# A change to a kernel

A Trainium2 kernel in raw Bass. Each change is traced through the code before it is run; then its result is given, and at the end why.

## The inputs

From the reference program:

~~~python
D_MODEL = 2048
BATCH = 1
SEQ = 256
DEPTH = 1
CHUNK = 64
H_A = 8
DK_A = 128
DV_A = 128
D_A = H_A * DK_A
H_B = 8
DH_B = 128
D_B = H_B * DH_B
N_PAST_CHUNKS = 8
BAND = N_PAST_CHUNKS + 1
REL_FUTURE = CHUNK - 1
REL_PAST = 2 * CHUNK - 1
N_REL = REL_FUTURE + REL_PAST + 1
D_FF = -(-8 * D_MODEL // (3 * 256)) * 256
N_IN = 4 * D_A + 3 * D_B + 2 * D_MODEL
EPS = 1e-6
N_MIXERS = 3
EXPAND = 2
D_INNER = EXPAND * D_MODEL
CHUNK_2 = 128
A_GROUPS = 8
A_GROUP_DIM = D_INNER // A_GROUPS
B_GROUPS = 8
B_GROUP_DIM = D_INNER // B_GROUPS
POOL_WINDOWS = (2, 4, 8, 16)
C_GROUPS = len(POOL_WINDOWS)
C_GROUP_DIM = D_INNER // C_GROUPS
_drawn_inputs = setup_inputs
def setup_inputs(seed=0):
    out = dict(first_inputs(seed))
    for name, value in second_inputs(seed + 1).items():
        if name != "x":
            out[name + "_2"] = value
    return out
def setup_inputs(seed=0):
    import zlib
    import numpy as np
    out = dict(_drawn_inputs(seed))
    spreads = {}
    factors = {'b_gate': 8.0,
     'norm_mix': 5.113,
     'norm_ffn': 15.246,
     'hgrn_lb_logits': 2.679,
     'hgrn_out_gain': 7.382,
     'q_gain': 8.0,
     'k_gain': 8.0,
     'rel_bias': 22.373,
     'a_v_gain_2': 59.624,
     'a_norm_2': 8.0,
     'a_b_s_2': 8.0}
    for name, (base, spread) in spreads.items():
        noise = np.random.default_rng([zlib.crc32(name.encode()), seed]).standard_normal(out[name].shape)
        drawn = base * np.exp(spread * noise) if base else spread * noise
        out[name] = __import__('jax').numpy.asarray(drawn.astype(out[name].dtype))
    for name, factor in factors.items():
        out[name] = (out[name] * factor).astype(out[name].dtype)
    return out
~~~

## The kernel

This version passes the check below. Parts that the changes do not touch are left out, as marked.

~~~python
from contextlib import ExitStack
import concourse.bass as bass
from concourse import mybir
ALU = mybir.AluOpType
ACT = mybir.ActivationFunctionType
F32 = mybir.dt.float32
F32R = mybir.dt.float32r
AX_X = mybir.AxisListType.X
P = 128
T = 256
TB = T // P
D = 2048
# ... lines 13 to 27 left out
NB = 512
UK = 2
RING = 4
LEVELS = 8
MASKED = 7
EXT = 384
MIXED = (2, 4, 6)
MIXED_FIRST = (4, 6)
MIXED_OUT = ((4, 8, 12, 16), (10, 14, 18))
# ... lines 37 to 42 stand in the diff
        self.first, self.stride = first, stride
        self.operand = operand
        self.pair = 2 * self.units
        assert self.pair % RING == 0
    def place(self, j):
        return (j // 2, j % 2) if self.form == "D" else (j % self.units, j // self.units)
class Chain:
    def __init__(self, eng, sem):
        self.eng, self.sem, self.base, self.step, self.at = eng, sem, 0, 0, 0
# ... lines 52 to 62 left out
def build(nc, x, w_in, b_gate, norm_mix, norm_ffn, lb_logits, out_gain, q_gain, k_gain, rel_bias,
# ... lines 64 to 66 left out
    with ctx:
# ... lines 68 to 79 left out
        raw = new("raw", [RING, UK, NB])
        w_hi = new("w_hi", [RING, UK, NB], F32R)
        w_lo = new("w_lo", [RING, UK, NB], F32R)
# ... lines 83 to 107 left out
        ax_two = at("ax_two", [UK, T], shared + 56 * KB)
# ... lines 109 to 116 left out
        a_two = at("a_two", [UK, T], shared + 56 * KB)
# ... lines 118 to 122 left out
        ff_hi = at("ff_hi", [PLACES, UK, T], a_at + 8 * KB, F32R)
        ff_lo = at("ff_lo", [PLACES, UK, T], a_at + 24 * KB, F32R)
# ... lines 125 to 127 left out
        y_hi = at("y_hi", [RING, UK, T], shared + 60 * KB, F32R)
        y_lo = at("y_lo", [RING, UK, T], shared + 68 * KB, F32R)
# ... lines 130 to 157 left out
        small = new("small", [64])
# ... lines 159 to 167 left out
        eps_c, gq_c = small[:, 0:1], small[:, 1:2]
        ssx, rx = small[:, 2:4], small[:, 4:6]
        mneg, psum_, rsum = small[:, 6:8], small[:, 8:10], small[:, 10:12]
        rv, rf = small[:, 12:14], small[:, 14:16]
        ssv = small[:, 16:32].rearrange("p (b g) -> p b g", b=TB)
        ssf = small[:, 32:40].rearrange("p (b g) -> p b g", b=TB)
        head_scale = small[:, 32:40]
        tot = small[:, 40:42]
        mpos = small[:, 42:44]
        ssx2 = small[:, 16:20].rearrange("p (b c) -> p b c", b=TB)
        r_tok = small[:, 44:46]
        head_sq = small[:, 16:16 + TB * H]
        r_x = at("r_x", [1, T], total_at)
        gp = ctx.enter_context(nc.psum_tensor("gp", [P, 2, 2, NB], F32))
        mx = ctx.enter_context(nc.psum_tensor("mx", [P, 4, NB], F32))
        turn_a, turn_b = mx[:, 2:4].rearrange("p a n -> p (a n)"), mx[:, 2:4].rearrange("p a (c t) -> p (a c) t", c=2)
        ext = nc.dram_tensor("ext", [H, EXT], F32, kind="Internal").ap()
        hankel = nc.dram_tensor("hankel", [H, P, T], F32, kind="Internal").ap()
        def sem(name):
            return ctx.enter_context(nc.semaphore(name))
# ... lines 188 to 193 stand in the diff
        op_ready = sem("op_ready")
        tile_turned = sem("tile_turned")
        tile_hi = sem("tile_hi")
        y_ready = sem("y_ready")
        scale_ready = sem("scale_ready")
        s_summed = sem("s_summed")
        s_hi_ready = sem("s_hi_ready")
# ... lines 201 to 211 left out
        z_done = sem("z_done")
# ... lines 213 to 296 left out
        S = [
            Segment(w_in, "T", 2, D, (0, NB), 2 * NB, a_op),
            Segment(w_in, "N", 1, D, (2 * DM, 2 * DM + NB), 2 * NB, a_op),
            Segment(w_in, "D", 1, D, (6 * DM, 6 * DM + NB), 2 * NB, a_op),
            Segment(w_in, "N", 1, D, (3 * DM, 3 * DM + NB), 2 * NB, a_op),
            Segment(w_in, "N", 2, D, (4 * DM, 4 * DM + NB), 2 * NB, a_op),
# ... lines 303 to 313 left out
        QF, IV, AV, G_IN, QK, GATES, PROJ_A, PROJ_B, OUT, FFN_IN, FFN_OUT, V_IN, UG_IN, Y_FIRST, Y_LAST = range(len(S))
        unit0, block0 = [0], [0]
        for s in S:
            unit0.append(unit0[-1] + s.steps * s.pair)
            block0.append(block0[-1] + s.steps * 2)
        OPS = {QF: DT, PROJ_A: H, PROJ_B: H, OUT: DT, FFN_IN: DT, V_IN: DT}
        ALONE = (QF, OUT, FFN_IN, V_IN)
# ... lines 321 to 325 left out
        TURN_M, TURN_H2, TURN_FF, TURN_H3, TURN_Y = 0, 4, 8, 8 + S[FFN_IN].steps, 12 + S[FFN_IN].steps
# ... lines 327 to 339 left out
        def mixed(k, i):
            if k == AV:
                return MIXED
            if k == FFN_OUT:
# ... lines 344 to 350 left out
        for k in (AV, FFN_IN, FFN_OUT, V_IN, UG_IN, Y_FIRST):
# ... lines 352 to 361 left out
        def tiles_ahead(k, i, j):
            ends_soon = isinstance(i, int) and i == S[k].steps - 1 and j >= S[k].pair - RING
            n = (j + RING) % S[k].pair
            if k == Y_LAST and not ends_soon:
                return Y_LAST, n % S[k].units * UK, j % RING
            if k == Y_FIRST and ends_soon:
                return Y_LAST, n * UK, j % RING
            if (k == Y_FIRST or k == UG_IN and ends_soon) and n % 2 == 0:
                return Y_FIRST, n // 2 * UK, n // 2 % PLACES
            if (k == FFN_OUT and not ends_soon or k == FFN_IN and ends_soon) and n % 2 == 0:
                return FFN_OUT, n // 2 * UK, place_of(i if k == FFN_OUT and j + RING == n else (i + 1) * (k == FFN_OUT), n // 2)
            return None
        def place_of(i, u):
# ... lines 375 to 380 stand in the diff
        block = ctx.enter_context(nc.Block())
        @block.sync
        def _(sp):
            def load_x(q):
                cols = slice(q * NB, (q + 1) * NB)
                for b in range(TB):
                    sp.dma_start(x_tok[:, b, cols], x[b * P:(b + 1) * P, cols]).then_inc(x_in[q], 16)
            load_x(0)
            def load(k, i):
                s = S[k]
                for j in range(s.pair):
                    if (k, i) == (0, 0) and j in (2, 4):
                        load_x(j // 2)
                        if j == 4:
# ... lines 395 to 400 stand in the diff
                    src = src.rearrange("(k p) n -> p k n", p=P)
                    if (k, i, j) == (0, 0, 0):
                        sp.dma_start(raw[:, 0, 0], src[:, 0]).then_inc(first_in, 16)
                        sp.dma_start(raw[:, 0, 1], src[:, 1]).then_inc(raw_in[0], 16)
                        continue
                    sp.dma_start(raw[:, j % RING], src).then_inc(raw_in[j % RING], 16)
            load(0, 0)
            with sp.Fori(1, S[0].steps) as i:
                load(0, i)
# ... lines 410 to 415 stand in the diff
            for n, (b, rows, count, cols) in enumerate(((0, rows_v, 1, slice(0, D // 2)), (0, rows_v, 2, slice(D // 2, D)),
                                                        (1, rows_v, 3, LAST_V), (1, rows_a, 1, LAST_A), (1, rows_v, 4, LAST_N))):
                sp.wait_ge(rows, count)
                sp.dma_start(out[b * P:(b + 1) * P, cols], x_tok[:, b, cols]).then_inc(out_done, 16)
            sp.wait_ge(out_done, 16 * 5)
        @block.gpsimd
        def _(pool):
            own = Chain(pool, gp_self)
# ... lines 424 to 479 left out
            pool.wait_ge(val_ready, 2)
            with pool.Fori(0, H) as h:
                pool.wait_ge(s_done, h + 1)
                pool.wait_ge(qk_copied, 8)
                pool.tensor_copy(q_head[:], g_a[:, 1, bass.ds(h, 1)].rearrange("p a t -> p (a t)")).then_inc(head_ready, 1)
                pool.wait_ge(exp_done, h + 1)
                pool.dma_start(hank[:], hankel[bass.ds(h, 1)].rearrange("a p t -> p (a t)")).then_inc(hank_in, 16)
# ... lines 487 to 492 stand in the diff
            with pool.Fori(0, G) as g:
                pool.wait_ge(sv_done, g + 1)
                pool.tensor_copy(v_one[:], v_g[:, bass.ds(g, 1)].rearrange("p a b n -> p (a b) n")).then_inc(v_one_in, 1)
            pool.wait_ge(unit_used, unit0[Y_FIRST])
            pool.dma_start(gain_fin[:, 0], final_norm.partition_broadcast(P)).then_inc(gain_in, 16)
# ... lines 498 to 507 stand in the diff
                        act.wait_ge(tile_hi, TURN_FF + (t + 1) // 4 + 1)
                    else:
                        act.wait_ge(y_ready, (t + 1) // 4 + 1)
                    act.activation(S[k].operand[0][:, place], (ff if k == FFN_OUT else y_all)[:, t:t + UK], ACT.Copy)
# ... lines 512 to 518 stand in the diff
                    if not (last and j >= s.pair - RING):
                        ahead(k, i, j)
                    if j % s.units == s.units - 1 and not (last and j == s.pair - 1):
                        b = j // s.units
                        act.wait_ge(unit_used, after(k, i, j + 1))
                        evac(i, b)
                    if mid is not None:
                        mid(i, j)
            def run(k, evac, per=0, final=False, mid=None, begin=0, end=None):
                steps = (S[k].steps if end is None else end) - final
# ... lines 529 to 541 left out
            act.activation(small[:, 62:63], eps_c, ACT.Copy)
            act.wait_ge(vec_ready, 1)
            def x_hi(g):
                act.wait_ge(turned, g + 1)
                for m in (2 * g, 2 * g + 1):
                    ins = act.activation(a_hi[:, m], mx[:, g % 4, (m % 2) * T:(m % 2 + 1) * T], ACT.Copy, scale=col(GAIN_MIX + m))
# ... lines 548 to 550 left out
            act.activation(w_hi[:, 0, 0], raw[:, 0, 0], ACT.Copy).then_inc(first_hi, 1)
            act.wait_ge(raw_in[0], 16)
            act.activation(w_hi[:, 0, 1], raw[:, 0, 1], ACT.Copy).then_inc(hi_ready, 1)
            x_hi(1)
            split(1, 16, None)
            x_hi(2)
            x_hi(3)
            split(2, 16, None)
            split(3, 16, None)
            act.sem_inc(o_copied, 1)
            act.sem_inc(exp_done, 1)
            def rms(dst, src, dim):
                return act.activation(dst, src, ACT.Sqrt, scale=1.0 / dim, bias=eps_c[0:dst.shape[0]])
            def x_squares(c):
# ... lines 565 to 568 left out
                act.sem_inc(x_squared, 1)
# ... lines 570 to 581 left out
            def x_sums_hi(i, j):
                if j in X_SUMS:
                    n = X_SUMS.index(j)
                    act.wait_ge(sx_summed, n + 1)
                    act.activation(sx_hi[:, n], sx_sum[:], ACT.Copy).then_inc(sx_hi_ready, 1)
            run(QF, none, mid=x_root, end=1)
# ... lines 588 to 606 left out
            def double_ahead(k, i, j):
                u, half = (j + RING) // 2, j % 2
                if u in mixed(k, i) and half == 1:
                    n = mixed(k, i).index(u)
# ... lines 611 to 614 left out
                    act.activation(t_of(k)[1][:], t_of(k)[0][:], ACT.Copy).then_inc(t_hi_ready, 1)
                    if k in (FFN_OUT, Y_FIRST):
                        act.wait_ge(sf_summed, sums_made(k, i, n))
                        act.activation(sf_hi[:], sf_sum[:], ACT.Copy).then_inc(sf_hi_ready, 1)
                else:
                    ahead(k, i, j)
            def parts(k, i):
                act.wait_ge(unit_used, after(k, i, last_unit(k, i) + 1))
                if not (isinstance(i, int) and dbl(k, i) == 0):
                    act.wait_ge(parts_read, dbl(k, i))
                act.activation(c_of(k)[:, 0], mx[:, 0], ACT.Copy)
                act.activation(c_of(k)[:, 1], mx[:, 1], ACT.Copy).then_inc(parts_copied, 1)
# ... lines 627 to 640 left out
            def second_out(i, half):
# ... lines 642 to 644 left out
                act.sem_inc(val_ready, 1)
                if half == 1:
                    act.sem_inc(parts_read, 1)
# ... lines 648 to 651 left out
            def cross_copy(h):
                act.wait_ge(prod_done, h * 3 + 4)
                act.wait_ge(pv_done, h + 1)
                act.activation(p_t[:, P:2 * P], mx[:, 3, 0:P], ACT.Copy).then_inc(cross_copied, 1)
            def out_copy(h):
                act.wait_ge(pv_done, h + 2)
                act.activation(q_a[:, h], mx[:, 3, T:2 * T], ACT.Copy).then_inc(o_copied, 1)
# ... lines 659 to 675 left out
            def qk_copy(n, r):
                act.wait_ge(qk_turned, 2 * n + r + 1)
                h0 = 4 * (n % 2) + 2 * r
                act.activation(g_a[:, 1 + n // 2, h0:h0 + 2].rearrange("p a t -> p (a t)"), mx[:, 2], ACT.Copy,
                               scale=(gq_c, vec[:, 1, K_GAIN:K_GAIN + 1])[n // 2]).then_inc(qk_copied, 1)
# ... lines 681 to 730 left out
            def attention(i, j):
# ... lines 732 to 737 left out
                if u == 2:
                    act.wait_ge(pt_done, h + 1)
                    act.activation(p_t[:], mx[:, 1, 0:3 * P], ACT.Copy).then_inc(pt_copied, 1)
                if u == 3:
                    act.wait_ge(pv_done, h + (H + 2))
                    act.activation(g_a[:, 1, bass.ds(h, 1)].rearrange("p a t -> p (a t)"), mx[:, 3, T:2 * T], ACT.Copy).then_inc(o_copied, 1)
# ... lines 744 to 748 left out
            act.wait_ge(unit_used, unit0[PROJ_A])
            act.wait_ge(o_copied, 2 * H + 1)
            for c in range(2):
                act.activation(a_hi[:, 4 * c:4 * c + 4], q_b[:, 4 * c:4 * c + 4], ACT.Copy).then_inc(op_hi, 4)
# ... lines 753 to 758 left out
            def merged_hi(n):
                act.wait_ge(tile_turned, TURN_M + n + 1)
                act.activation(m_hi[:, 4 * n:4 * n + 4], turn_b, ACT.Copy).then_inc(tile_hi, 1)
# ... lines 762 to 773 left out
            def squares(n):
# ... lines 775 to 778 left out
                if n == 3:
                    act.sem_inc(sq_ready, 1)
            def stat_hi(n, turn, gain):
# ... lines 782 to 784 left out
                if n:
                    act.wait_ge(op_ready, op0[FFN_IN if turn == TURN_H2 else V_IN] + 4 * n)
# ... lines 787 to 789 left out
            def mixed_hi(n, turn):
                act.wait_ge(s_summed, n + (3 if turn == TURN_H3 else 0))
                act.activation(s_hi[:, n - 1], s_sum[:], ACT.Copy).then_inc(s_hi_ready, 1)
            def residual(k, turn, gain):
# ... lines 794 to 796 left out
                def mid(i, j):
                    units = S[k].units
                    n = 2 * i + j // units - 1
                    if k == OUT and (i, j) == (0, 1):
                        merged_hi(3)
                    if j % units == 1 and n >= 0:
                        squares(n)
                    if j % units == 2 and n >= 0:
                        stat_hi(n, turn, gain)
                    if j % units == 5 and n >= 1:
                        mixed_hi(n, turn)
# ... lines 808 to 824 left out
            def ff_copy(i):
                act.wait_ge(tile_turned, i + (TURN_FF + 1))
                act.activation(ff[:, bass.ds(i * 4, 4)].rearrange("p a t -> p (a t)"), turn_a, ACT.Copy).then_inc(tile_hi, 1)
# ... lines 828 to 841 left out
            def rows_hi(n, j):
                if j == 0:
                    scaled_rows(FFN_OUT, n // 2, 0)
                if j == 1:
                    stat_hi(n, TURN_H3, GAIN_A)
                    scaled_rows(FFN_OUT, n // 2, 1)
# ... lines 848 to 856 left out
            def fo_first(i, j):
                if j == 3:
                    ff_copy(S[FFN_IN].steps - 1)
            def fo_second(i, j):
                rows_hi(0, j - 1)
            double_step(FFN_OUT, 0, None, fo_first)
            double_step(FFN_OUT, 1, None, fo_second)
            def v_first(i, j):
# ... lines 865 to 870 left out
                if j == 2:
                    act.wait_ge(ws_turned, 1)
                    act.activation(ws_t[:, 1].rearrange("p g n -> p (g n)"), mx[:, 0:2].rearrange("p a n -> p (a n)"),
                                   ACT.Copy).then_inc(ws_copied, 1)
            def v_out(i, half):
                dst = [v_g[:, bass.ds(i * 2 + half, 1), t].rearrange("p a n -> p (a n)") for t in range(TB)]
                for t, c in enumerate(((0, 3), (2, 1))[half]):
                    own.link(act.activation(dst[t], c_part[:, c], ACT.Gelu_apprx_tanh, scale=r_tok[:, t:t + 1]))
                if half == 1:
                    act.sem_inc(parts_read, 1)
# ... lines 881 to 891 left out
            act.sem_inc(sums, 1)
            def ug(i, half):
                for t, c in enumerate(((0, 3), (2, 1))[half]):
                    ins = act.activation(c_part[:, c], c_part[:, c], (ACT.Gelu_apprx_tanh, ACT.Silu)[half],
                                         scale=r_tok[:, t:t + 1])
                if half == 1:
                    ins.then_inc(ug_acted, 1)
            def sv_copy(g):
# ... lines 900 to 902 left out
                for c in range(4):
                    ins = act.activation(y_one[:, c], mx[:, c // 2, (c % 2) * T:(c % 2 + 1) * T], ACT.Copy,
                                         scale=vec[:, 0, bass.ds(g * 4 + (V_GAIN + c), 1)])
                ins.then_inc(sv_copied, 1)
            def w_copy(g):
                act.wait_ge(tile_turned, g + (TURN_Y + 1))
                act.activation(w_turned.rearrange("p a t -> p (a t)"), turn_a, ACT.Copy).then_inc(tile_hi, 1)
# ... lines 910 to 935 left out
            def block_squares(n):
                fin_square(n, 0)
                own.link(fin_square(n, 1))
                act.sem_inc(fin_squared, 1)
# ... lines 940 to 944 left out
            step(Y_LAST, 0, last_squares, last=True, mid=y_last)
            for t in range(TB):
                own.link(fin_square(3, t))
                act.sem_inc(fin_squared, 1)
                act.wait_ge(sums2, 4 + t)
                rms(rf[:, t:t + 1], tot[:, t:t + 1], D).then_inc(rstd_ready, 1)
            act.wait_ge(scale_ready, 3)
            act.activation(x_tok[:, 1, LAST_A], x_tok[:, 1, LAST_A], ACT.Copy, scale=rf[:, 1:2]).then_inc(rows_a, 1)
# ... lines 953 to 960 stand in the diff
                    hi, lo = S[k].operand
                    dve.tensor_tensor(lo[:, place], src, hi[:, place].bitcast(F32), ALU.subtract)
                dve.tensor_tensor(w_lo[:, slot], raw[:, slot], w_hi[:, slot], ALU.subtract).then_inc(lo_ready, 1)
            def ends(k, i, j):
                return k == OUT and (i, j) == (S[k].steps - 1, S[k].pair - 1)
            def step(k, i, evac, last=False, mid=None):
                s = S[k]
                for j in range(s.pair):
                    if not (last and j >= s.pair - RING):
                        if ends(k, i, j):
                            dve.wait_ge(unit_used, after(k, i, j + 1))
                            evac(i, 1)
                        split(j % RING, after(k, i, RING + j + 1), tiles_ahead(k, i, j))
                    if j % s.units == s.units - 1 and not ends(k, i, j) and not (last and j == s.pair - 1):
                        b = j // s.units
                        dve.wait_ge(unit_used, after(k, i, j + 1))
# ... lines 977 to 979 left out
            def run(k, evac, per=0, final=False, mid=None, begin=0, end=None):
                steps = (S[k].steps if end is None else end) - final
# ... lines 982 to 992 left out
            dve.memset(small[:, 0:1], EPS).then_inc(warm, 1)
            dve.memset(ones[:], 1.0).then_inc(warm, 1)
            dve.memset(gp[:, 0, 0, 0:1], 0.0).then_inc(bank_free[0], 1)
            dve.memset(gp[:, 1, 0, 0:1], 0.0).then_inc(bank_free[1], 1)
            dve.wait_ge(vec_t, 1)
            dve.tensor_copy(vec[:, 0, 0:DT], gp[:, 1, 0, 0:DT]).then_inc(vec_ready, 1)
# ... lines 999 to 1007 left out
            dve.tensor_tensor(w_lo[:, 0, 0], raw[:, 0, 0], w_hi[:, 0, 0], ALU.subtract).then_inc(first_lo, 1)
            dve.wait_ge(hi_ready, 1)
            dve.tensor_tensor(w_lo[:, 0, 1], raw[:, 0, 1], w_hi[:, 0, 1], ALU.subtract).then_inc(lo_ready, 1)
            x_lo(1)
            split(1, 2)
            x_lo(2)
            x_lo(3)
            split(2, 3)
            split(3, 4)
            dve.sem_inc(p_ready, 1)
            def scaled(dst, b, factors):
                dve.tensor_tensor(dst, gp[:, b].rearrange("p a (c t) -> p (a c) t", c=2), factors[:].broadcast_to([P, 4, T]),
                                  ALU.mult).then_inc(bank_free[b], 1)
            def channel_vectors():
# ... lines 1022 to 1026 left out
                dve.tensor_copy(vec[:, 0, DT:ROWS0], gp[:, 1, 0, DT:ROWS0])
                own.link(dve.tensor_copy(vec[:, 1, 0:ROWS1], gp[:, 1, 1, 0:ROWS1]))
                own.link(dve.tensor_scalar(gq_c, vec[:, 1, Q_GAIN:Q_GAIN + 1], DH ** -0.5, None, ALU.mult))
                dve.sem_inc(vec_ready, 1)
# ... lines 1031 to 1034 left out
            def bounds():
                dve.wait_ge(lb_exp, 1)
                own.link(dve.tensor_tensor(lbw[:, 0], lbw[:, 2], lbw[:, 3], ALU.add))
                own.link(dve.reciprocal(lbw[:, 1], lbw[:, 0]))
                own.link(dve.tensor_tensor(lbw[:, 4], lbw[:, 2], lbw[:, 1], ALU.mult))
                own.link(dve.tensor_scalar(lbw[:, 5], lbw[:, 4], -1.0, 1.0, ALU.mult, ALU.add))
            def x_inverse_(i, j):
# ... lines 1042 to 1044 left out
                if j == 5:
                    dve.wait_ge(x_squared, 2)
                    dve.tensor_reduce(ssx, ssx2, AX_X, ALU.add).then_inc(x_summed, 1)
# ... lines 1048 to 1051 left out
                if j == 6:
                    dve.wait_ge(x_rooted, 1)
                    own.link(dve.reciprocal(rx, rx))
                    own.link(dve.tensor_scalar(mpos, ssx, 1.0 / D, EPS, ALU.mult, ALU.add))
                    own.link(dve.tensor_tensor(mneg, rx, rx, ALU.mult))
                    own.link(dve.tensor_tensor(mneg, mneg, mpos, ALU.mult))
                    own.link(dve.tensor_scalar(mneg, mneg, -0.5, 1.5, ALU.mult, ALU.add))
# ... lines 1059 to 1071 left out
            run(QF, qf_first, mid=x_inverse_, end=1)
            def x_sums(i, j):
                if j in X_SUMS:
                    n = X_SUMS.index(j)
                    two = slice(UK * MIXED[n], UK * MIXED[n] + UK)
                    own.link(dve.tensor_tensor(ax_two[:], a_hi[:, two].bitcast(F32), a_lo[:, two].bitcast(F32), ALU.add))
                    a11, a21, a12, a22 = ax_two[:, 0, 0:P], ax_two[:, 0, P:T], ax_two[:, 1, 0:P], ax_two[:, 1, P:T]
                    own.link(dve.tensor_tensor(sx_sum[:, 0], a21, a22, ALU.add))
# ... lines 1080 to 1082 left out
                    dve.sem_inc(sx_summed, 1)
                if j - 1 in X_SUMS:
                    n = X_SUMS.index(j - 1)
                    dve.wait_ge(sx_hi_ready, n + 1)
                    own.link(dve.tensor_tensor(sx_lo[:, n], sx_sum[:], sx_hi[:, n].bitcast(F32), ALU.subtract))
                    dve.sem_inc(sx_ready, 1)
            run(QF, qf_out, mid=x_sums, begin=1)
            def decays(h, buf, part_):
# ... lines 1091 to 1103 left out
                if part_ == 1:
# ... lines 1105 to 1107 left out
                    dve.tensor_scalar(z[:, c3:T], scan[:, c3:T], scan[:, c3 - 1:c3], None, ALU.add)
                    own.link(dve.tensor_scalar(z[:, 0:c1], scan[:, 0:c1], scan[:, c1 - 1:c1], -1.0, ALU.subtract, ALU.mult))
                    dve.tensor_scalar(z[:, 0:c1], z[:, 0:c1], scan[:, c2 - 1:c2], None, ALU.add).then_inc(z_ready, 1)
            def sums_within(h):
                lf = f_a[:, bass.ds(h, 1)].rearrange("p a t -> p (a t)")
                for c in range(T // CHUNK):
                    c0, c1 = c * CHUNK, (c + 1) * CHUNK
                    ins = dve.tensor_tensor_scan(scan[:, c0:c1], ones[:, 0:CHUNK], lf[:, c0:c1], 0.0, ALU.mult, ALU.add)
                own.link(ins)
            def scores(h, b):
# ... lines 1118 to 1123 left out
                own.link(dve.tensor_reduce(dst, masked[:].rearrange("p l t -> p t l"), AX_X, ALU.add))
                dve.tensor_tensor(dst[0:CHUNK, CHUNK:P], dst[0:CHUNK, CHUNK:P],
                                  part8[0:CHUNK, MASKED * P:MASKED * P + CHUNK], ALU.add).then_inc(p_ready, 1)
            def weight_sums(k, i, n, j):
                slots = (j % RING, (j + 1) % RING)
                for q, slot in enumerate(slots):
                    use = (unit0[k] + RING + j + q) // RING + 1
                    dve.wait_ge(raw_in[slot], i * (16 * S[k].pair // RING) + 16 * use)
                if not (isinstance(i, int) and pairs(k, i, n) == 0):
                    dve.wait_ge(t_lo_ready, pairs(k, i, n))
                if k in (FFN_OUT, Y_FIRST):
                    if k == FFN_OUT:
# ... lines 1136 to 1138 left out
                    t = mixed(k, i)[n] * UK
                    f = ff if k == FFN_OUT else y_all
                    a11, a21, a12, a22 = f[:, t, 0:P], f[:, t, P:T], f[:, t + 1, 0:P], f[:, t + 1, P:T]
                    own.link(dve.tensor_tensor(sf_sum[:, 0], a21, a22, ALU.add))
                    dve.tensor_tensor(sf_sum[:, 2], a11, a21, ALU.subtract)
                    own.link(dve.tensor_tensor(sf_sum[:, 1], sf_sum[:, 0], a11, ALU.subtract))
                    dve.tensor_tensor(sf_sum[:, 3], a12, sf_sum[:, 1], ALU.subtract).then_inc(sf_summed, 1)
                (b11, b21), (b12, b22) = [[raw[:, slot, kk] for kk in range(UK)] for slot in slots]
                own.link(dve.tensor_tensor(t_of(k)[0][:, 0], b22, b12, ALU.subtract))
                dve.tensor_tensor(b12, b12, b11, ALU.subtract)
                own.link(dve.tensor_tensor(t_of(k)[0][:, 1], b11, t_of(k)[0][:, 0], ALU.add))
                dve.tensor_tensor(t_of(k)[0][:, 2], b21, t_of(k)[0][:, 1], ALU.subtract).then_inc(t_summed, 1)
            def double_ahead(k, i, j):
# ... lines 1152 to 1158 stand in the diff
                    if k in (FFN_OUT, Y_FIRST):
                        dve.wait_ge(sf_hi_ready, sums_made(k, i, mixed(k, i).index(u)))
                        dve.tensor_tensor(sf_lo[:], sf_sum[:], sf_hi[:].bitcast(F32), ALU.subtract).then_inc(sf_ready, 1)
            def parts(k, i):
                dve.wait_ge(parts_copied, dbl(k, i) + 1)
                dve.wait_ge(t_used, pairs(k, i, len(mixed(k, i))))
                own.link(dve.tensor_tensor(c_of(k)[:, 2], mx[:, 2], c_of(k)[:, 0], ALU.add))
                own.link(dve.tensor_tensor(c_of(k)[:, 3], mx[:, 3], c_of(k)[:, 2], ALU.add))
                own.link(dve.tensor_tensor(c_of(k)[:, 2], c_of(k)[:, 2], c_of(k)[:, 1], ALU.add))
                dve.tensor_tensor(c_of(k)[:, 1], c_of(k)[:, 3], c_of(k)[:, 1], ALU.add).then_inc(parts_added, 1)
            def whole(k, i, half):
                for m in range(TB):
                    if m == 0:
                        dve.wait_ge(z_done, 2 * dbl(k, i) + (half + 1))
                    else:
                        dve.wait_ge(unit_used, after(k, i, S[k].pair - 1 + half))
# ... lines 1175 to 1177 left out
                    ins = dve.tensor_tensor(c_of(k)[:, c], gp[:, half, m], c_of(k)[:, c], ALU.add)
                ins.then_inc(bank_free[half], 1)
            def rows_with_parts(k, i):
                for half in range(2):
                    for m in range(TB):
                        dve.wait_ge(parts_added, dbl(k, i) + 1)
                        xn = x_tok[:, m, (2 * i + half) * NB:(2 * i + half + 1) * NB]
                        ins = dve.tensor_tensor(xn, c_part[:, ((0, 2), (3, 1))[m][half]], xn, ALU.add)
                own.link(ins)
                dve.sem_inc(parts_read, 1)
            def rows_whole(k, i, half):
                for m in range(TB):
                    if m == 0:
                        dve.wait_ge(z_done, 2 * dbl(k, i) + (half + 1))
                    else:
                        dve.wait_ge(unit_used, after(k, i, S[k].pair - 1 + half))
                    xn = x_tok[:, m, (2 * i + half) * NB:(2 * i + half + 1) * NB]
                    ins = dve.tensor_tensor(xn, gp[:, half, m], xn, ALU.add)
                    if k == Y_FIRST:
                        own.link(ins)
                        dve.sem_inc(evac_v, 1)
                if k == Y_FIRST:
                    dve.sem_inc(bank_free[half], 1)
                else:
                    ins.then_inc(bank_free[half], 1)
            def double_step(k, i, head, mid):
                for j in range(S[k].pair):
                    if j == 0 and not (isinstance(i, int) and i == 0):
                        head(i - 1)
                    if j == last_unit(k, i):
                        parts(k, i)
                        if k in (FFN_OUT, Y_FIRST):
                            rows_with_parts(k, i)
                    sooner = k == FFN_IN and isinstance(i, int) and i == S[k].steps - 1
                    if j in (S[k].pair - 3, S[k].pair - 1 - sooner):
                        half = 0 if j == S[k].pair - 3 else 1
                        if k in (FFN_OUT, Y_FIRST):
# ... lines 1215 to 1219 left out
            def double_loop(k, begin, end, head, mid):
                with dve.Fori(begin, end) as i:
                    own.enter(i - begin, 2 * len(MIXED) + 3)
                    double_step(k, i, head, mid)
                    own.leave(end - begin)
            def no_mid(i, j):
                pass
            def hgrn_first(i, j):
                if j == 1:
                    dve.wait_ge(sig_ready, 2)
                    for h in range(H):
                        ins = dve.tensor_scalar(f_a[:, h], f_a[:, h], lbw[:, 5, h:h + 1], lbw[:, 4, h:h + 1], ALU.mult, ALU.add)
                    own.link(ins)
                if j == 2:
                    own.link(dve.tensor_scalar(keys[:], f_a, -1.0, 1.0, ALU.mult, ALU.add))
# ... lines 1235 to 1258 left out
            def qk_sums(i, b):
                dve.wait_ge(qk_squared, 2 * i + b + 1)
                dve.tensor_reduce(head_scale, by_head(qk_tok[:]), AX_X, ALU.add).then_inc(qk_summed, 1)
# ... lines 1262 to 1282 left out
            def norms(i, j):
                if j == 1:
                    dve.wait_ge(sq_ready, 1)
                    dve.tensor_reduce(head_sq, wide[:].rearrange("p a (t d) -> p (a t) d", d=DH), AX_X, ALU.add).then_inc(ms_done, 1)
# ... lines 1287 to 1334 left out
            def proj_a(i, b):
                ga = gate_block(i, b)
                dve.tensor_tensor(ga, gp[:, b], ga, ALU.mult).then_inc(bank_free[b], 1)
            def proj_b(i, b):
                ga, gb = gate_block(i, b), gate_block(i + 2, b)
                own.link(dve.tensor_tensor(gb, gp[:, b], gb, ALU.mult))
                dve.sem_inc(bank_free[b], 1)
                own.link(dve.tensor_tensor(ga, ga, gb, ALU.add))
                dve.sem_inc(evac_v, 1)
# ... lines 1344 to 1373 left out
            def residual(k, turn, gain):
# ... lines 1375 to 1380 left out
                def mid(i, j):
                    units = S[k].units
                    n = 2 * i + j // units - 1
                    if k == OUT and (i, j) == (0, 2):
                        merged_lo(3)
                    if j % units == 3 and n >= 0:
                        stat_lo(n, turn, gain)
                    if j % units == 6 and n >= 1:
                        mixed_lo(n, turn)
                return evac, mid
            def mean_square(r):
                dve.wait_ge(sq_ready, 2 + r)
                own.link(dve.tensor_reduce(tot, ssf, AX_X, ALU.add))
                dve.sem_inc(sums2, 1)
# ... lines 1395 to 1411 left out
            def product(i):
                dve.wait_ge(silu_made, i + 1)
                dve.wait_ge(tile_turned, i + TURN_FF)
                dve.wait_ge(bank_free[1], freed(FFN_IN, i + 1))
# ... lines 1416 to 1450 left out
            def ug_first(i, j):
                if j == 3:
                    dve.wait_ge(sums, 1)
                    own.link(dve.tensor_reduce(tot, ssv, AX_X, ALU.add))
                    dve.sem_inc(sums2, 1)
# ... lines 1456 to 1485 left out
            def fin(i, b):
                for t in range(TB):
                    xf = x_tok[:, t, (2 + b) * NB:(3 + b) * NB]
                    own.link(dve.tensor_tensor(xf, gp[:, b, t], xf, ALU.add))
                    dve.sem_inc(evac_v, 1)
                dve.sem_inc(bank_free[b], 1)
# ... lines 1492 to 1510 left out
            def last_sum(t):
                xf = x_tok[:, t, LAST_N]
                own.link(dve.tensor_tensor(xf, gp[:, 1, t], xf, ALU.add))
                dve.sem_inc(evac_v, 1)
                own.link(dve.tensor_tensor(scaled_last, xf, gain_fin[:, 0, LAST_N], ALU.mult))
                dve.wait_ge(fin_squared, 4 + t)
                own.link(dve.tensor_reduce(tot[:, t:t + 1], ssf[:, t], AX_X, ALU.add))
                dve.sem_inc(sums2, 1)
# ... lines 1519 to 1527 left out
            dve.wait_ge(unit_used, after(Y_LAST, 0, S[Y_LAST].pair))
            last_sum(1)
            dve.sem_inc(scale_ready, 1)
# ... lines 1531 to 1533 left out
        def _(pe):
            def unit(k, i, j, rows=None):
                s = S[k]
                hi, lo = s.operand
                b, u, slot = j // s.units, j % s.units, j % RING
                first_unit = isinstance(i, int) and (k, i, j) == (0, 0, 0)
                pe.wait_ge(first_lo if first_unit else lo_ready, after(k, i, j + 1))
                for kk in range(UK):
                    if first_unit and kk == 1:
                        pe.wait_ge(lo_ready, 1)
                    t = u * UK + kk
                    first = u == 0 and kk == 0
                    last = u == s.units - 1 and kk == UK - 1
                    for m in range(4 if s.form == "T" else 2) if rows is None else rows:
                        for p, (wp, ap) in enumerate(((w_hi, hi), (w_hi, lo), (w_lo, hi))):
                            if s.form == "T":
                                out_ = gp[:, b, m // 2, (m % 2) * T:(m % 2 + 1) * T]
                                stat, mov = wp[:, slot, kk, m * P:(m + 1) * P], ap[:, t, :]
                                start = first and m % 2 == 0 and p == 0
                            else:
                                out_ = gp[:, b, m, :]
                                stat = ap[:, slot, kk, m * P:(m + 1) * P] if k == Y_LAST else ap[:, t, m * P:(m + 1) * P]
                                mov = wp[:, slot, kk, :]
                                start = first and p == 0
                            ins = pe.matmul(out_, stat, mov, start=start, stop=last and p == 2, skip_group_check=True)
                if rows != (0,):
                    ins.then_inc(unit_used, 1)
                elif j == s.pair - 1:
                    ins.then_inc(first_rows, 1)
            def step(k, i, mid, end=None):
                s = S[k]
                for j in range(s.pair if end is None else end):
                    if j % s.units == 0:
                        b = j // s.units
                        pe.wait_ge(bank_free[b], i + (block0[k] // 2 + 1))
                    if k in OPS:
                        pe.wait_ge(op_ready, op0[k] + (j % s.units + 1) * UK)
                    unit(k, i, j)
                    if mid is not None:
                        mid(i, j)
            def run(k, mid=None, begin=0, end=None):
                end = S[k].steps if end is None else end
                if end - begin == 1:
                    step(k, begin, mid)
                    return
                with pe.Fori(begin, end) as i:
                    step(k, i, mid)
            pe.wait_ge(warm, 2)
            def keep_warm(n):
                for _ in range(n):
                    pe.matmul(mx[:, 3, 0:P], ones[:], ones[:], start=True, stop=True, skip_group_check=True)
# ... lines 1585 to 1588 left out
            pe.transpose(gp[:, 1, 0, 0:DT], vec_rows[0:DT, 0], ident[0:DT, 0:DT]).then_inc(vec_t, 1)
# ... lines 1590 to 1599 left out
            def turn_vectors():
                pe.wait_ge(vec_in, 16 * 7)
                pe.wait_ge(vec_ready, 1)
                pe.transpose(gp[:, 1, 0, 0:ROWS0], vec_rows[0:ROWS0, 0], ident[0:ROWS0, 0:ROWS0])
                pe.transpose(gp[:, 1, 1, 0:ROWS1], vec_rows[0:ROWS1, 1], ident[0:ROWS1, 0:ROWS1]).then_inc(vec_t, 1)
            turn_in(0)
            keep_warm(8)
            for credit in (prod_done, pv_done, s_done, sv_done):
                pe.sem_inc(credit, 1)
            def three(out_, stat, mov, start, stop):
                for p, (sp_, mp) in enumerate(((0, 0), (1, 0), (0, 1))):
                    ins = pe.matmul(out_, stat[sp_], mov[mp], start=start and p == 0, stop=stop and p == 2,
                                    skip_group_check=True)
                return ins
            def operand(k, i, u, kk, m):
                if k == FFN_OUT:
                    return [x_[:, place_of(i, u), kk, m * P:(m + 1) * P] for x_ in (ff_hi, ff_lo)]
# ... lines 1617 to 1622 stand in the diff
                    slot = (2 * u + half) % RING
# ... lines 1624 to 1629 stand in the diff
                                        u == 0 and kk == 0, u == end and kk == UK - 1)
                        if u == end and m == 0:
                            ins.then_inc(z_done, 1)
                    ins.then_inc(unit_used, 1)
                    mid(i, 2 * u + half)
            def shared_banks(k, i):
                if isinstance(i, int) and i == 0:
                    if k == AV:
# ... lines 1638 to 1640 left out
                    elif k == FFN_OUT:
# ... lines 1642 to 1651 left out
                elif k == FFN_IN:
                    pe.wait_ge(tile_hi, i + TURN_FF)
                elif k == FFN_OUT:
# ... lines 1655 to 1660 left out
            def mixed_pair(k, i, u, mid):
                n = mixed(k, i).index(u)
                first, last = n == 0, n == len(mixed(k, i)) - 1
                s0, s1 = 2 * u % RING, (2 * u + 1) % RING
                a11, a12, a22 = [operand(k, i, u, kk, m) for kk, m in ((0, 0), (1, 0), (1, 1))]
                if k in (FFN_OUT, Y_FIRST):
                    s1_, s2_, s3_, s4_ = [[x_[:, q] for x_ in (sf_hi, sf_lo)] for q in range(4)]
                else:
                    s1_, s2_, s3_, s4_ = [[x_[:, MIXED.index(u), q] for x_ in ((sx_hi, sx_lo) if k == AV else (s_hi, s_lo))]
                                      for q in range(4)]
                wt = lambda slot, kk: [w_[:, slot, kk] for w_ in (w_hi, w_lo)]
# ... lines 1672 to 1674 left out
                pe.wait_ge(lo_ready, after(k, i, 2 * u + 1))
                three(mx[:, 0], a11, wt(s0, 0), first, last)
                three(gp[:, 0, 0], a12, wt(s0, 1), False, False).then_inc(unit_used, 1)
                mid(i, 2 * u)
                pe.wait_ge(lo_ready, after(k, i, 2 * u + 2))
                if k in (FFN_OUT, Y_FIRST):
                    pe.wait_ge(sf_ready, sums_made(k, i, n))
                three(mx[:, 1], s1_, wt(s1, 0), first, last)
                three(gp[:, 1, 0], s4_, wt(s1, 1), False, False).then_inc(unit_used, 1)
# ... lines 1684 to 1686 left out
                three(gp[:, 0, 1], a22, tt(2), False, False).then_inc(t_used, 1)
                mid(i, 2 * u + 1)
            def double_step(k, i, mid):
                for u in range(S[k].units):
                    if k in OPS:
                        pe.wait_ge(op_ready, op0[k] + (u + 1) * UK)
                    (mixed_pair if u in mixed(k, i) else plain_pair)(k, i, u, mid)
            def x_spread_(i, j):
# ... lines 1695 to 1700 left out
                if j == 9:
                    pe.wait_ge(x_inverse, 1)
                    pe.matmul(mx[:, 2, 0:T], ones[:], scan[:], start=True, stop=True, skip_group_check=True).then_inc(x_spread, 1)
                if j == 6:
                    pe.wait_ge(vec_ready, 2)
            run(QF, mid=x_spread_, end=1)
# ... lines 1707 to 1712 left out
            def level_products(h, b, buf):
# ... lines 1714 to 1718 left out
                pe.matmul(part8[:, 0:P], key_head[buf][:, tb], q_a[:, bass.ds(h, 1), tb].rearrange("p a t -> p (a t)"),
                          start=True, stop=True, skip_group_check=True)
                for l in range(MASKED - 1):
                    pe.matmul(part8[:, (l + 1) * P:(l + 2) * P], decay[buf][:, l, tb], decay[buf][:, l, tb],
                              start=True, stop=True, skip_group_check=True)
                c0 = b * P
                pe.matmul(part8[0:CHUNK, MASKED * P:MASKED * P + CHUNK], decay[buf][:, LEVELS - 2, c0:c0 + CHUNK],
                          decay[buf][:, LEVELS - 2, c0 + CHUNK:c0 + P], start=True, stop=True,
                          skip_group_check=True).then_inc(prod_done, 1)
            def values(h):
                pe.wait_ge(v_ready, h + 1)
                pe.wait_ge(o_copied, h + 1)
                pe.matmul(mx[:, 3, T:2 * T], v_head[:, 0], p_t[:, 0:T], start=True, stop=False, skip_group_check=True)
                pe.matmul(mx[:, 3, T + P:2 * T], v_head[:, 1], p_t[:, T:3 * P], start=False, stop=True,
                          skip_group_check=True).then_inc(pv_done, 1)
            def values_by_token(h):
                pe.wait_ge(v_ready, h + 1)
                pe.wait_ge(o_copied, h + 1)
                pe.matmul(mx[:, 3, T:T + P], p_t[:, 0:P], v_head[:, 0], start=True, stop=True, skip_group_check=True)
                pe.matmul(mx[:, 3, T + P:2 * T], p_t[:, P:2 * P], v_head[:, 0], start=True, stop=False, skip_group_check=True)
                pe.matmul(mx[:, 3, T + P:2 * T], p_t[:, 2 * P:3 * P], v_head[:, 1], start=False, stop=True,
                          skip_group_check=True).then_inc(pv_done, 1)
# ... lines 1741 to 1744 left out
            def hgrn(i, j):
# ... lines 1746 to 1750 left out
                if u == 4:
                    level_products(h, 1, b)
                    pe.wait_ge(o_copied, h + 1)
                    pe.matmul(mx[:, 3, 0:P], decay[b][:, LEVELS - 1, 0:P], decay[b][:, LEVELS - 1, P:T], start=True,
                              stop=True, skip_group_check=True).then_inc(prod_done, 1)
# ... lines 1756 to 1786 left out
            def attention(i, j):
                h, u = (i - 2) * 4 + j // 4, j % 4
                if u == 0:
# ... lines 1790 to 1797 left out
                    pe.matmul(s_[:, P:3 * P], q_head[:, P:T], kh, start=True, stop=True,
                              skip_group_check=True).then_inc(s_done, 1)
# ... lines 1800 to 1836 left out
            def turn_ff(i):
                pe.wait_ge(parts_added, dbl(FFN_IN, i + 1))
                pe.wait_ge(parts_read, dbl(FFN_IN, i + 1))
# ... lines 1840 to 1934 left out
~~~

## The check

Each version is built for the chip and then run in the instruction-level simulator with its race detector on. The run must end, and the outputs must be finite and agree with the reference within bounds. A version can fail by a data race, a semaphore race, a deadlock, NaN or inf, wrong values, a read of memory that it has not written, or a refusal by the build. The simulator fills memory that was never written with NaN and refuses most reads of bytes that still belong to an earlier tile.

## Change 1, to the kernel above

~~~diff
--- before.py
+++ after.py
@@ -37,6 +37,7 @@
 MIXED_V = (6,)
 MIXED_Y = (4, 8, 12)
 PLACES = 3
+ADDED = (7, 11, 15)
 class Segment:
     def __init__(self, weights, form, steps, rows, first, stride, operand):
         self.w, self.form, self.steps, self.units = weights, form, steps, rows // (UK * P)
@@ -188,6 +189,8 @@
         raw_in = [sem(f"raw_in{s}") for s in range(RING)]
         hi_ready = sem("hi_ready")
         lo_ready = sem("lo_ready")
+        neg_ready = sem("neg_ready")
+        lo_added = [sem(f"lo_added{n}") for n in range(len(ADDED))]
         unit_used = sem("unit_used")
         bank_free = [sem(f"bank_free{i}") for i in range(2)]
         op_hi = sem("op_hi")
@@ -375,6 +378,8 @@
             return (i * S[FFN_OUT].units + u) % PLACES
         def sums_made(k, i, n):
             return (len(MIXED_OUT[0] + MIXED_OUT[1]) if k == Y_FIRST else (0, len(MIXED_OUT[0]))[i]) + n + 1
+        def added(k, unit):
+            return k == FFN_IN and unit in ADDED
         X_SUMS = (2, 6, 11)
         def after(k, i, units):
             return i * S[k].pair + (unit0[k] + units)
@@ -395,6 +400,12 @@
                             load_x(3)
                     if (k, i) != (0, 0) or j >= RING:
                         sp.wait_ge(lo_ready, after(k, i, j + 1 - RING))
+                    if added(k, j - RING):
+                        sp.wait_ge(lo_added[ADDED.index(j - RING)], i * 16 + 16)
+                    if k == FFN_IN and j == RING - 1 and i > 0:
+                        sp.wait_ge(lo_added[-1], i * 16)
+                    if (k, i, j) == (FFN_OUT, 0, RING - 1):
+                        sp.wait_ge(lo_added[-1], 16 * S[FFN_IN].steps)
                     u, half = s.place(j)
                     c = s.first[half]
                     src = s.w[u * UK * P:(u + 1) * UK * P, bass.ds(i * s.stride + c, NB)]
@@ -410,6 +421,10 @@
             for k in range(1, len(S)):
                 if S[k].steps == 1:
                     load(k, 0)
+                    continue
+                if k in (FFN_IN, FFN_OUT):
+                    for i in range(S[k].steps):
+                        load(k, i)
                     continue
                 with sp.Fori(0, S[k].steps) as i:
                     load(k, i)
@@ -487,6 +502,10 @@
                 head_values(h, 1)
             pool.wait_ge(op_ready, op0[FFN_IN] + DT)
             pool.dma_start(ws_raw[:], a_w_s.rearrange("g p q -> p g q")).then_inc(ws_in, 16)
+            for i in range(S[FFN_IN].steps):
+                for n, unit in enumerate(ADDED):
+                    pool.wait_ge(neg_ready, i * len(ADDED) + (n + 1))
+                    pool.dma_start(w_lo[:, unit % RING].bitcast(F32), raw[:, unit % RING], accum_op=ALU.add).then_inc(lo_added[n], 16)
             pool.wait_ge(ws_turned, 1)
             pool.dma_start(bs_all[:].rearrange("p g n -> p (g n)"), a_b_s.partition_broadcast(P)).then_inc(bs_in, 16)
             pool.wait_ge(sums, 1)
@@ -498,10 +517,12 @@
         @block.scalar
         def _(act):
             own = Chain(act, act_self)
-            def split(slot, use, used, tiles=None):
+            def split(slot, use, used, tiles=None, by_dma=False):
                 act.wait_ge(raw_in[slot], use)
                 if used is not None:
                     act.wait_ge(unit_used, used)
+                if by_dma:
+                    act.activation(w_lo[:, slot], raw[:, slot], ACT.Copy, scale=-1.0).then_inc(neg_ready, 1)
                 if tiles is not None:
                     k, t, place = tiles
                     if k == FFN_OUT:
@@ -512,7 +533,8 @@
                 act.activation(w_hi[:, slot], raw[:, slot], ACT.Copy).then_inc(hi_ready, 1)
             def ahead(k, i, j):
                 n = unit0[k] + RING + j
-                split(j % RING, i * (16 * S[k].pair // RING) + 16 * (n // RING + 1), after(k, i, j + 1), tiles_ahead(k, i, j))
+                split(j % RING, i * (16 * S[k].pair // RING) + 16 * (n // RING + 1), after(k, i, j + 1), tiles_ahead(k, i, j),
+                      added(k, j + RING))
             def step(k, i, evac, last=False, mid=None):
                 s = S[k]
                 for j in range(s.pair):
@@ -953,8 +975,11 @@
         @block.vector
         def _(dve):
             own = Chain(dve, dve_self)
-            def split(slot, n, tiles=None):
+            def split(slot, n, tiles=None, by_dma=False):
                 dve.wait_ge(hi_ready, n)
+                if by_dma:
+                    dve.memset(small[:, 60:61], 0.0).then_inc(lo_ready, 1)
+                    return
                 if tiles is not None:
                     k, t, place = tiles
                     src = (ff if k == FFN_OUT else y_all)[:, t:t + UK]
@@ -1152,7 +1177,7 @@
                 u, half = (j + RING) // 2, j % 2
                 if u in mixed(k, i) and half == 0:
                     weight_sums(k, i, mixed(k, i).index(u), j)
-                split(j % RING, after(k, i, RING + j + 1), tiles_ahead(k, i, j))
+                split(j % RING, after(k, i, RING + j + 1), tiles_ahead(k, i, j), added(k, j + RING))
                 if u in mixed(k, i) and half == 1:
                     dve.wait_ge(t_hi_ready, pairs(k, i, mixed(k, i).index(u) + 1))
                     dve.tensor_tensor(t_of(k)[2][:], t_of(k)[0][:], t_of(k)[1][:].bitcast(F32), ALU.subtract).then_inc(t_lo_ready, 1)
@@ -1617,6 +1642,22 @@
                 if k == Y_FIRST:
                     return [x_[:, u % PLACES, kk, m * P:(m + 1) * P] for x_ in (ff_hi, ff_lo)]
                 return [x_[:, UK * u + kk, m * P:(m + 1) * P] for x_ in (a_hi, a_lo)]
+            def added_unit(k, i, u, half):
+                slot = (2 * u + half) % RING
+                for m in range(TB):
+                    for kk in range(UK):
+                        for stat in operand(k, i, u, kk, m):
+                            pe.matmul(gp[:, half, m], stat, w_hi[:, slot, kk], start=False, stop=False, skip_group_check=True)
+            def added_low(k, i, u, half):
+                slot, end = (2 * u + half) % RING, S[k].units - 1
+                pe.wait_ge(lo_added[ADDED.index(2 * u + half)], i * 16 + 16)
+                for m in range(TB):
+                    for kk in range(UK):
+                        ins = pe.matmul(gp[:, half, m], operand(k, i, u, kk, m)[0], w_lo[:, slot, kk], start=False,
+                                        stop=u == end and kk == UK - 1, skip_group_check=True)
+                    if u == end and m == 0:
+                        ins.then_inc(z_done, 1)
+                return ins
             def plain_pair(k, i, u, mid):
                 end = S[k].units - 1
                 for half in range(2):
@@ -1624,6 +1665,12 @@
                     if u == 0:
                         pe.wait_ge(bank_free[half], freed(k, i))
                     pe.wait_ge(lo_ready, after(k, i, 2 * u + half + 1))
+                    if added(k, 2 * u + half):
+                        added_unit(k, i, u, half)
+                        ins = added_low(k, i, u, half)
+                        ins.then_inc(unit_used, 1)
+                        mid(i, 2 * u + half)
+                        continue
                     for m in range(TB):
                         for kk in range(UK):
                             ins = three(gp[:, half, m], operand(k, i, u, kk, m), [w_[:, slot, kk] for w_ in (w_hi, w_lo)],
~~~

### Trace

1. Hunks in order.
- `ADDED = (7, 11, 15)`; `neg_ready`, `lo_added[0..2]`: four new semaphores.
- `added(k, unit)`: true only for FFN_IN with unit 7, 11 or 15.
- SP `load`: extra waits on `lo_added`; FFN_IN and FFN_OUT are unrolled in Python.
- Pool: per step, three accumulating DMAs `raw[:, 3]` into `w_lo[:, 3]`, placed after the `ws_raw` DMA.
- Scalar `split`: with `by_dma`, writes `w_lo = -raw` before `w_hi`. `ahead` passes the flag.
- Vector `split`: with `by_dma`, a memset of `small[:, 60:61]` carries the `lo_ready` increment. `double_ahead` passes the flag.
- PE: `added_unit` and `added_low` replace the `three` calls for those units, in banks `gp[:, 1, 0]` and `gp[:, 1, 1]`.

2. Which units are these? D = 2048 rows gives 2048/256 = 8 units per half, so `pair` = 16. D_FF = 22*256 = 5632, which is 11 blocks of 512, so 11 steps. Units 7, 11, 15 are pairs 3, 5, 7, half 1, and all sit in slot 3. MIXED is (2, 4, 6) and MIXED_FIRST is (4, 6), so no added unit falls in a mixed pair. Mixed units use slots 0 and 1, so the in-place change of `b12` in `raw` never touches slot 3.

3. Is the arithmetic right? `w_lo` is an F32R buffer, so the activation with scale -1.0 stores -round(raw), the negative of `w_hi`, as rounding to nearest is symmetric. The DMA adds raw: raw - hi, the same remainder as the Vector subtract. Were `w_lo` unrounded, the result would be 0 and the low term lost; the F32R output dtype closes that. The sum is not rounded again on the way in through `bitcast(F32)`, but a remainder of the discarded low bits is short, so the value holds.

4. Is the DMA legal? It is issued from GpSimd, and the Trainium skill's DMA page ties accumulate to SWDGE. Both sides are F32 after the bitcast, so there is no cast. Each partition moves 2*512*4 = 4096 contiguous bytes, with partitions in dim 0. Whether the builder objects to an F32R matmul operand whose last writer was an F32 DMA, the Trainium skill does not say; a residual risk.

5. Does the accumulate meet another access? The same page warns that nothing holds the destination bytes between its read and its write.
- Before it: Scalar waits `unit_used` for unit j (3, 7 or 11), the last reader of slot 3, then writes and increments `neg_ready`. The count for step i, n is 3i+n+1: 1, 2, 3 first, 16..18 at i=5, 33 at the end. The Pool wait matches each.
- After it: PE waits `lo_added[n] >= 16i+16` before reading `w_lo`. The next Scalar or Vector write of slot 3 follows `unit_used` of that unit, hence follows PE and the DMA. Vector's next subtract is behind `hi_ready`, which is behind that same wait.

6. Does SP refill `raw[:, 3]` too early? `lo_ready` no longer shows that the DMA has read raw. Load j=11 has j-RING=7 and waits `lo_added[0] >= 16i+16`; j=15 does the same for unit 11. Unit 15 is refilled by j=3 of the next step, which waits `lo_added[-1] >= 16i`: 16 at i=1, 80 at i=5, 160 at i=10. FFN_OUT (0, 3) waits 176. Every refill is covered. `i > 0` is evaluated only with k == FFN_IN, where i is now a Python integer. Tuple comparison with a loop register stops at a differing k.

7. Semaphore sharing: each `lo_added[n]` has one DMA in flight. Its next DMA needs a `neg_ready` count from the following step, after PE consumed the previous one. SP's wait for 16i, with i increments possible by then, cannot be met by partial counts from two DMAs. No semaphore race is found.

8. Vector's early `return` skips the `tiles` work. Is it ever needed there? For FFN_IN, `tiles_ahead` returns tiles only with `ends_soon`, that is j >= 12; the flag holds at j = 3, 7, 11. Nothing is lost. Scalar handles tiles regardless.

9. The memset: columns of `small` in the printed slices end at 45, plus 62. Column 60 is free there. Successive memsets are separated by the chain `lo_ready`, PE, `unit_used`, `hi_ready`. Vector's `lo_ready` increment still follows `hi_ready`, so PE's `w_hi` read is covered.

10. PE order. `three` gives (hi, w_hi), (lo, w_hi), (hi, w_lo). `added_unit` issues the first two for both m; `added_low` issues the third with `operand(...)[0]`. All have start=False, and u >= 3, so accumulation is already open. At u=7, `z_done` goes on the last m=0 matmul and `unit_used` on the last m=1 matmul; each instruction has one increment. After `z_done`, Vector's `whole` reads `gp[:, 1, 0]` while PE writes only `gp[:, 1, 1]`, another bank. No collision arises.

11. Deadlock? PE at unit 7 of step 0 waits for Pool, and Pool first waits `op_ready >= op0[FFN_IN] + DT`, all 16 tiles. Formerly PE needed only 8 there. Scalar reaches `ahead(3)` after unit 3, and can run on to mid 6 but not `ahead(7)`. So the last four tiles must be finished by mids up to 6, on PE, Scalar and Vector. The first-step mids of FFN_IN are left out. In OUT, a block's `stat_hi` comes at j%8==2 and `stat_lo` at 3; `rows_hi` places `stat_hi(n, TURN_H3, ...)` just as early. MIXED_FIRST starts at pair 4, which also fits the turn's `mx[:, 2:4]` being freed by then. The printed pattern points to completion before unit 7, though the deciding lines are unseen.

12. Other cycles: Scalar writes neg for unit 11 after unit 7 is used, and its raw load waits only `lo_added[0]`, which precedes that use. Unit 15 follows likewise. After the loop, Pool's next wait is `ws_turned`, whose DMA input `ws_raw` was issued before the loop. No printed line closes a cycle.

13. Weighing: the riskiest new access is the DMA's read of `raw[:, 3]` and update of `w_lo[:, 3]`. It is closed by `neg_ready` before, `lo_added` waits on PE and SP after, and `unit_used` on Scalar. The residues are the `op_ready` wait in step 0 and an unseen builder rule on F32R. The forecast is a pass.

Verdict before the run: it passes the check (chance of passing: 73 in 100).

### Result

The version passed the check. It also gave the right result on a Trainium2 chip.

## Why change 1 passed

A near version failed with a semaphore race:

~~~text
SemaphoreRace: DVE (I-6556) increments semaphore 105:lo_ready from 251 to 252 and is not ordered after SP (I-881)'s wait for it >= 251, which can be met by DVE (I-6554) (incremented it to 251) and also by this update: on hardware the wait may pass after either.
~~~

From that version to this one:

~~~diff
--- before.py
+++ after.py
@@ -979,5 +979,5 @@
                 dve.wait_ge(hi_ready, n)
                 if by_dma:
-                    dve.sem_inc(lo_ready, 1)
+                    dve.memset(small[:, 60:61], 0.0).then_inc(lo_ready, 1)
                     return
                 if tiles is not None:
~~~

The place most easily broken is `lo_ready` on units whose low part comes by DMA. Vector no longer computes `w_lo` there, so it only has to count the unit. The line that keeps it right is `dve.memset(small[:, 60:61], 0.0).then_inc(lo_ready, 1)`.

In the near version that line was `dve.sem_inc(lo_ready, 1)`. The message shows I-6554 raising `lo_ready` to 251 and I-6556 raising it to 252. I-6556 is ordered neither after SP's wait for 251 nor after I-6554's increment, so that wait may pass on either. I-6554 is likely the subtract of the unit before, in slot 2, whose `raw` SP's `load` refills after this wait. The wait on `hi_ready` between them says nothing of that subtract's completion. On a chip the refill could then overtake its read of `raw` (not run).

The rule is on the Trainium skill's PSUM page: a sequencer instruction waits only for earlier ones to be dispatched, while an engine-attached update fires on completion, and the Vector queue is strict FIFO. The memset puts the count back on the engine behind the subtract.

The DMA itself is held by `neg_ready`, the `lo_added` waits of PE and SP, and Scalar's wait on `unit_used`.

The trace in hindsight. The forecast was right, but step 13 names only the DMA as the riskiest access: steps 5 and 6 close that. The real trap, the order of the `lo_ready` increments, was not tested. Step 7 examines `lo_added` alone before "No semaphore race is found", and step 9 checks the memset's bytes and `hi_ready`, not the previous increment.

Step 12 is false in "its raw load waits only `lo_added[0]`": that load, j = 11, also waits `lo_ready` through unit 7.

Step 11 rested on left-out mids and step 3 on the rounding of F32R. The result settles both for this kernel, and step 4's doubt about the builder and an F32R operand last written by a DMA.

To carry over. When a change removes the Vector work that carried a shared counting semaphore, check that the replacement increment is ordered after the earlier increments, as on an engine instruction behind them, or after the waits that count them; a sequencer `sem_inc` behind an engine instruction's increment, with neither a wait for either nor an explicit drain between, is not.
